# A change to a kernel

A Trainium2 kernel in raw Bass. Each change is traced through the code before it is run; then its result is given, and at the end why.

## The inputs

From the reference program:

~~~python
D_MODEL = 1024
BATCH = 1
SEQ = 512
DEPTH = 1
A_HEADS = 8
A_KV_HEADS = 2
A_HEAD_DIM = 64
WINDOW = 128
BLOCK = 128
N_BUCKETS = 32
MAX_DISTANCE = 128
B_HEADS = 4
B_KEY_DIM = 64
B_VAL_DIM = 128
B_RANK = 16
GATE_TAU = 16.0
CHUNK = 64
N_GROUPS = 4
EXPERTS_PER_GROUP = 8
TOP_K = 2
D_EXPERT = 256
EPS = 1e-6
NEG_INF = -1e30
IN_SPLITS = (
    A_HEADS * A_HEAD_DIM,
    A_KV_HEADS * A_HEAD_DIM,
    A_KV_HEADS * A_HEAD_DIM,
    B_HEADS * B_KEY_DIM,
    B_HEADS * B_KEY_DIM,
    B_HEADS * B_VAL_DIM,
    B_HEADS * B_VAL_DIM,
    B_RANK,
    D_MODEL,
    D_MODEL,
)
IN_WIDTH = sum(IN_SPLITS)
kernel_name = "hybrid_swa_gla_hier_moe_encoder"
_drawn_inputs = setup_inputs
def setup_inputs(seed: int = 0) -> dict:
    key = jax.random.key(seed)
    ks = jax.random.split(key, 22)
    f32 = jnp.float32
    def nrm(k, shape, scale):
        return jax.random.normal(k, shape, f32) * scale
    bk = B_HEADS * B_KEY_DIM
    return {
        "x": nrm(ks[0], (BATCH, SEQ, D_MODEL), 1.0),
        "w_in": nrm(ks[1], (DEPTH, D_MODEL, IN_WIDTH), D_MODEL ** -0.5),
        "rel_bias": nrm(ks[2], (N_BUCKETS, A_HEADS), 0.5),
        "attn_sink": nrm(ks[3], (DEPTH, A_HEADS), 0.5),
        "gla_wr_fwd": nrm(ks[4], (DEPTH, B_RANK, bk), B_RANK ** -0.5),
        "gla_br_fwd": nrm(ks[5], (DEPTH, bk), 0.1),
        "gla_wr_bwd": nrm(ks[6], (DEPTH, B_RANK, bk), B_RANK ** -0.5),
        "gla_br_bwd": nrm(ks[7], (DEPTH, bk), 0.1),
        "gla_norm": 1.0 + nrm(ks[8], (DEPTH, B_VAL_DIM), 0.01),
        "w_branch_a": nrm(ks[9], (DEPTH, A_HEADS * A_HEAD_DIM, D_MODEL), (A_HEADS * A_HEAD_DIM) ** -0.5),
        "w_branch_b": nrm(ks[10], (DEPTH, B_HEADS * B_VAL_DIM, D_MODEL), (B_HEADS * B_VAL_DIM) ** -0.5),
        "w_out": nrm(ks[11], (DEPTH, D_MODEL, D_MODEL), D_MODEL ** -0.5),
        "norm_mix": 1.0 + nrm(ks[12], (DEPTH, D_MODEL), 0.01),
        "norm_ffn": 1.0 + nrm(ks[13], (DEPTH, D_MODEL), 0.01),
        "router_group_w": nrm(ks[14], (DEPTH, D_MODEL, N_GROUPS), D_MODEL ** -0.5),
        "router_group_b": nrm(ks[15], (DEPTH, N_GROUPS), 0.01),
        "router_expert_w": nrm(ks[16], (DEPTH, D_MODEL, N_GROUPS * EXPERTS_PER_GROUP), D_MODEL ** -0.5),
        "router_expert_b": nrm(ks[17], (DEPTH, N_GROUPS * EXPERTS_PER_GROUP), 0.01),
        "expert_w_gate": nrm(ks[18], (DEPTH, N_GROUPS, EXPERTS_PER_GROUP, D_MODEL, D_EXPERT), D_MODEL ** -0.5),
        "expert_w_up": nrm(ks[19], (DEPTH, N_GROUPS, EXPERTS_PER_GROUP, D_MODEL, D_EXPERT), D_MODEL ** -0.5),
        "expert_w_down": nrm(ks[20], (DEPTH, N_GROUPS, EXPERTS_PER_GROUP, D_EXPERT, D_MODEL), D_EXPERT ** -0.5),
        "norm_final": 1.0 + nrm(ks[21], (D_MODEL,), 0.01),
    }
def setup_inputs(seed=0):
    import zlib
    import numpy as np
    out = dict(_drawn_inputs(seed))
    spreads = {}
    factors = {'attn_sink': 28.272,
     'gla_br_bwd': 2.861,
     'gla_norm': 17.917,
     'router_group_b': 44.267,
     'router_expert_b': 14.642,
     'norm_final': 30.056,
     'rel_bias': 2.855,
     'norm_ffn': 4.923}
    for name, (base, spread) in spreads.items():
        noise = np.random.default_rng([zlib.crc32(name.encode()), seed]).standard_normal(out[name].shape)
        drawn = base * np.exp(spread * noise) if base else spread * noise
        out[name] = __import__('jax').numpy.asarray(drawn.astype(out[name].dtype))
    for name, factor in factors.items():
        out[name] = (out[name] * factor).astype(out[name].dtype)
    return out
~~~

## The kernel

This version passes the check below. Parts that the changes do not touch are left out, as marked.

~~~python
import math
from contextlib import ExitStack
import numpy as np
import concourse.bass as bass
from concourse import mybir
F32 = mybir.dt.float32
F32R = mybir.dt.float32r
BF16 = mybir.dt.bfloat16
I32 = mybir.dt.int32
U32 = mybir.dt.uint32
ALU = mybir.AluOpType
ACT = mybir.ActivationFunctionType
AX = mybir.AxisListType.X
P = 128
SEQ = 512
D = 1024
NT = SEQ // P
KC = D // P
HEADS, DH = 8, 64
GRP = 4
# ... lines 21 to 23 left out
GH, GK, GV, RANK = 4, 64, 128, 16
CHUNK = 64
# ... lines 26 to 89 left out
def hybrid_encoder(nc, x, w_in, rel_bias, attn_sink, wr_f, br_f, wr_b, br_b, gla_norm, w_a, w_b, w_out,
# ... lines 91 to 93 left out
    z_dram = nc.dram_tensor("expert_rows", (2 * SEQ, D), F32).ap()
    v_dram = nc.dram_tensor("bias_by_distance", (HEADS, 512), F32).ap()
    ctx = ExitStack()
    with ctx:
# ... lines 98 to 110 left out
        ss3, rstd3 = sb("ss3", [P, NT]), sb("rstd3", [P, NT])
# ... lines 112 to 116 left out
        rs = sb("rs", [P, 8, NT])
# ... lines 118 to 133 left out
        WSLOT = 2 * (3 * D * FE) // P
        PART = WSLOT // 6
        XH, XL = 0, KC * 512
        YA = XL + KC * 512
# ... lines 138 to 146 left out
        at_ = REST
# ... lines 148 to 150 left out
        kl = place_at(at_ + 2 * 512, "k_low", 512, F32R)
        at_ += 3 * 512
        bias = v3(place_at(at_, "bias", HEADS * BAND), BAND)
        at_ += HEADS * BAND
        startup = place_at(at_, "startup", 2048)
        s_sb = v3(place_at(at_, "s_sb", 2 * BAND), BAND)
        at_ += 2 * BAND
        p_sb = v3(place_at(at_, "p_sb", 2 * BAND), BAND)
        at_ += 2 * BAND
        pT = place_at(at_, "pT", 6 * 512)[:, :].rearrange("p (v k n) -> p v k n", v=2, k=3)
        at_ += 6 * 512
        RAWS = 2
        JOBW = KC * GW
        wh1, wl1 = place_at(at_, "w1_high", 2 * JOBW, F32R), place_at(at_ + 2 * JOBW, "w1_low", 2 * JOBW, F32R)
        at_ += 4 * JOBW
        RAW1 = at_
        raw1 = place_at(at_, "w1", RAWS * (JOBW // 2))
        END1 = at_ + RAWS * (JOBW // 2)
        onehot, maskrow = startup[0:BKT, 0:512], startup[0:HEADS, 512:1024]
        relb, vrow = startup[0:BKT, 1700:1700 + HEADS], startup[0:HEADS, 1024:1536]
        g8 = startup[0:KC, 1536:1536 + P]
        at_ = REST
        qdT = v3(place_at(at_, "qdT", GH * 512), 512)
        at_ += GH * 512
        la = v3(place_at(at_, "la", NT * 512), 512)
        la_f = la.rearrange("p t n -> p (t n)")
        at_ += NT * 512
        e12_f = place_at(at_, "e12", 4 * 512)
        e12 = e12_f[:, :].rearrange("p (i j n) -> p i j n", i=2, j=2)
        at_ += 4 * 512
        kend = v3(place_at(at_, "kend", NT * 512), 512)
        kend_f = kend.rearrange("p t n -> p (t n)")
        at_ += NT * 512
        S_all = v3(place_at(at_, "S_all", NT * 512), 512)
        S_f = S_all.rearrange("p t n -> p (t n)")
        at_ += NT * 512
        kiT = v3(place_at(at_, "kiT", 2 * 512), 512)
        at_ += 2 * 512
        st = v3(place_at(at_, "states", NCH * 512), 512)
        at_ += NCH * 512
        sigB0 = place_at(at_, "sig0", 512)
        at_ += 512
        MG = at_
        mg = v3(place_at(at_, "merged", KC * 512), 512)
        at_ += KC * 512
        YB = at_
# ... lines 197 to 203 left out
        at_ = max(at_, END1)
# ... lines 205 to 207 left out
        lnbuf = kend
# ... lines 209 to 211 left out
        x2 = v3(place_at(YB, "x2", NT * D), D)
# ... lines 213 to 223 left out
        assert YA + 2 * WSLOT + PART <= MG
        parts = [[slot01[:, k_ * WSLOT + i_ * PART:k_ * WSLOT + (i_ + 1) * PART] for i_ in range(6)] for k_ in range(2)]
        parts.append([slot2a[:, 0:PART], slot2a[:, PART:2 * PART]]
                     + [slot2b[:, i_ * PART:(i_ + 1) * PART] for i_ in range(3)] + [slot2c[:, :]])
        xg = [place_at(MG + i_ * D, f"xg{i_}", D)[:, :] for i_ in range(3)]
        xgT = v3(place_at(D, "xgT", D), P)
        y_sb = [place_at(a_, n_, D)[:, :] for a_, n_ in ((0, "y0"), (2 * D, "y1"), (MG + 3 * D, "y2"))]
        h_silu, h_sb = place_at(3 * D, "h_silu", FE)[:, :], place_at(3 * D + FE, "h_sb", FE)[:, :]
        hT = v3(place_at(3 * D + 2 * FE, "hT", 2 * P), P)
        zt = place_at(YA, "zt", NT * 2 * D)[:, :].rearrange("p (t w n) -> p t w n", t=NT, w=2)
        gfin = place_at(YA + WSLOT, "gfin", D)[:, :]
        junk3 = place_at(YA + NT * 2 * D, "squares3", D)
        bank = [ctx.enter_context(nc.psum_tensor(f"bank{i}", [P, 512], F32)) for i in range(8)]
        names = """ident_in const_in norm_in onehot_in small_in x_in0 x_in1 x_in2 x_in3 v_out toep_in res_in gffn_in gfin_in
            raw1_in0 raw1_in1 hi_done lo_done w_used raw2_in0 raw2_in1 hi2_done lo2_done w2_used mh_done ml_done
            v_done vrow_done gc_done gcol_done
            mean_done ssA_done ssD_done rstd_done xn_done xT_done xh_done xl_done q_hi q_lo k_hi k_lo tokp_done tok_out
            lg_done mx_done nmx_done exp_done norm_done pt_done ptT_out pv_done ya_hi ya_out
            rt_done rT_out z_done abs_done ln_done la_done dk_done dec_done cum_done ecum_done kd_done kend_done
            gt_done gt_out kt_out sc_done sc_out s_zero u_done u_out st_done o_done o_sq o_rs silu_done gs_done yt_in yt_done yb_hi yb_out
# ... lines 244 to 250 stand in the diff
        raw2_in = [s[f"raw2_in{i}"] for i in range(2)]
        w_rows = w_in.rearrange("(c p) n -> p c n", p=P)
        TOK_ORDER = [0, 3, 1, 2]
        jobs = [("q", 0), ("q", 1), ("k", 0)] + [("tok", g) for g in TOK_ORDER]
        def raw1_view(k):
            v = raw1[:, (k % RAWS) * (JOBW // 2):(k % RAWS + 1) * (JOBW // 2)]
            n = {"q": 256, "k": P, "tok": GW}[jobs[k // 2][0]]
            return v[:, 0:4 * n].rearrange("p (c n) -> p c n", c=4)
        def job_view(w, J):
            n = {"q": 256, "k": P, "tok": GW}[jobs[J][0]]
            at = (J % 2) * JOBW
# ... lines 262 to 317 left out
        def _(sp):
# ... lines 319 to 338 left out
            for k in range(2 * len(jobs)):
# ... lines 340 to 342 left out
                if k >= RAWS:
                    sp.wait_ge(s["lo_done"], k - RAWS + 1)
# ... lines 345 to 353 left out
            def load_unit(u):
                kind, side, j = units[u]
                if u >= 2:
                    sp.wait_ge(s["lo2_done"], u - 1)
# ... lines 358 to 363 left out
                elif side == 0:
                    d4 = dst.rearrange("p (c n) -> p c n", c=4)
                    for kv in range(2):
                        rows = w_a[kv * GRP * DH:(kv + 1) * GRP * DH, 256 * j:256 * (j + 1)]
                        sp.dma_start(d4[kv * DH:(kv + 1) * DH, :, :], rows.rearrange("(g d) n -> d g n", d=DH)).then_inc(to, 16)
# ... lines 369 to 380 left out
            sp.wait_ge(s["lo_done"], 2 * len(jobs))
# ... lines 382 to 384 left out
            sp.wait_ge(s["yt_done"], NT)
            sp.wait_ge(s["yt_in"], NT)
            sp.wait_ge(s["o_sq"], NT)
            sp.wait_ge(s["br_done"], KC)
            sp.dma_start(gffn, norm_ffn.partition_broadcast(P)).then_inc(s["gffn_in"], 16)
            for u in range(FREE, len(units)):
# ... lines 391 to 396 left out
                if 8 <= k < 8 + NT:
                    sp.dma_start(x2[:, k - 8, :], x[(k - 8) * P:(k - 7) * P, :]).then_inc(s["res_in"], 16)
# ... lines 399 to 416 left out
            again = sp.value_load(acti[0:1, (ROUNDS - 1) * PAIRS:(ROUNDS - 1) * PAIRS + 1], min_val=0, max_val=1)
            with sp.If(again > 0):
                done = sp.alloc_register("sp_pairs_done")
                sp.reg_mov(done, 0)
                with sp.Fori(0, ROUNDS - 1) as r:
                    with sp.Fori(0, PAIRS) as j:
                        act_ = sp.value_load(acti[0:1, bass.ds(PAIRS * r + j, 1)], min_val=0, max_val=1)
                        with sp.If(act_ > 0):
                            n = PAIRS + sp.snap(done, min_val=0, max_val=P)
                            load_pair(0, j, lambda m: used(m, n - 1))
                            sp.reg_add(done, done, 1)
            used(2, 13)
            sp.dma_start(gfin, norm_final.partition_broadcast(P)).then_inc(s["gfin_in"], 16)
            sp.wait_ge(s["moe_done"], 1)
            for t in range(NT):
# ... lines 432 to 438 stand in the diff
        def _(pool):
            roots = [0]
            nc.gpsimd.memset(half[:], -0.5).then_inc(s["mean_done"], 1)
            def inverse_root(dst, sums, n):
                nc.gpsimd.tensor_scalar(dst, sums, 1.0 / n, EPS, ALU.mult, ALU.add).then_inc(s["mean_done"], 1)
                roots[0] += 1
                pool.wait_ge(s["mean_done"], roots[0] + 1)
                return nc.gpsimd.tensor_tensor(dst, dst, half[:, 0:dst.shape[1]], ALU.pow)
            for t in range(NT):
                pool.wait_ge(s["ssD_done" if t % 2 else "ssA_done"], t // 2 + 1)
                inverse_root(rstd[:, t:t + 1], ss[:, t:t + 1], D).then_inc(s["rstd_done"], 1)
# ... lines 450 to 454 left out
            for k in sorted(SPLITS.values()):
                pool.wait_ge(s["hi_done"], k + 1)
                pool.wait_ge(s["lo_done"], k)
                for raw, h, l in half_pieces(k):
                    ins = nc.gpsimd.tensor_tensor(l, raw, h.bitcast(F32), ALU.subtract)
                ins.then_inc(s["lo_done"], 1)
            pool.wait_ge(s["exp_done"], NI)
            nc.gpsimd.memset(rT[0:32, :], 1.0).then_inc(s["s_zero"], 1)
            pool.wait_ge(s["pv_done"], NT)
            pool.wait_ge(s["tokp_done"], NGRP * NT)
            for k, zeros in enumerate((S_f, st[0:GK, 0, :], st[GK:P, NCH - 1, :])):
                pool.wait_ge(s["s_zero"], k + 1)
                nc.gpsimd.memset(zeros, 0.0).then_inc(s["s_zero"], 1)
            pool.wait_ge(s["s_zero"], 4)
            for b in range(NT):
                pool.wait_ge(s["ecum_done"], 3 * (b + 1))
                for d in range(2):
                    v = kend[:, b, :].rearrange("p (h d k) -> p h d k", h=GH, d=2)[:, :, d, :]
                    kk = tok[:, b, BK_AT:BV_AT].rearrange("p (h k) -> p h k", h=GH)
                    ins = nc.gpsimd.tensor_tensor(v, v, kk, ALU.mult)
                ins.then_inc(s["kend_done"], 1)
            for b in range(NT):
                pool.wait_ge(s["o_sq"], b + 1)
                inverse_root(ors[:, b, :], oss[:, b, :], GV).then_inc(s["o_rs"], 1)
# ... lines 479 to 487 left out
            def gather(t, n, k, prev):
                if prev:
                    pool.wait_ge(s["xt_done"], 2 * n - 4)
                nc.gpsimd.tensor_copy(gcolm[:, k:k + 1], gtab[:, bass.ds(t, 1)]).then_inc(s["gcolm_done"], 1)
                pool.wait_ge(s["gcolm_done"], n + 1)
                pool.sem_inc(s["pool_step"], 1)
# ... lines 494 to 496 left out
            def scatter(t, n, k):
                pool.wait_ge(s["y_outA"], n + 2)
                nc.gpsimd.tensor_copy(zcol[:, k:k + 1], ztab[:, bass.ds(t, 1)]).then_inc(s["zcol_done"], 1)
                pool.wait_ge(s["y_outD"], n + 2)
                pool.sem_inc(s["pool_step"], 1)
                pool.wait_ge(s["zcol_done"], n + 1)
                pool.sem_inc(s["pool_step"], 1)
                pool.indirect_dma_start(out=z_dram, out_offset=bass.IndirectOffsetOnAxis(ap=zcol[:, k:k + 1], axis=0),
# ... lines 505 to 518 left out
            with pool.If(again > 0):
                done = pool.alloc_register("pool_pairs_done")
                pool.reg_mov(done, 0)
                with pool.Fori(0, ROUNDS - 1) as r:
                    with pool.Fori(0, PAIRS) as j:
                        act_ = pool.value_load(acti[0:1, bass.ds(PAIRS * r + j, 1)], min_val=0, max_val=1)
                        with pool.If(act_ > 0):
                            dv = pool.snap(done, min_val=0, max_val=P)
                            n = PAIRS + dv
                            pool.wait_ge(s["xt_done"], 2 * n)
                            pool.sem_inc(s["pool_step"], 1)
                            gather(PAIRS + PAIRS * r + j, n, 0, False)
                            scatter(PAIRS + PAIRS * r + j, n, 0)
                            pool.wait_ge(s["scattered0"], 16 * dv + 16 * 7)
                            pool.sem_inc(s["pool_step"], 1)
                            pool.reg_add(done, done, 1)
            pool.sem_inc(s["moe_done"], 1)
# ... lines 536 to 541 stand in the diff
            def tr(out_, in_):
                n = in_.shape[0]
                return nc.tensor.transpose(out_, in_, K["ident"][0:n, 0:n])
            THREE = ((0, 0), (0, 1), (1, 0))
            def product(out_, stat, mov, first, last):
                for q_, (a_, b_) in enumerate(THREE):
                    ins_ = mm(out_, stat[a_], mov[b_], start=first and q_ == 0, stop=last and q_ == 2)
                return ins_
            pe.wait_ge(s["ident_in"], 16)
            pe.wait_ge(s["norm_in"], 16)
            tr(bank[KC - 1][:, 0:KC], g8).then_inc(s["gc_done"], 1)
            for t in range(NT):
# ... lines 554 to 560 left out
            for J in range(2):
                for c in range(KC):
                    if J == 0:
                        pe.wait_ge(s["xl_done"], c + 1)
                    if c % 4 == 0:
                        pe.wait_ge(s["lo_done"], 2 * J + c // 4 + 1)
# ... lines 567 to 573 left out
                ins.then_inc(s["w_used"], 1)
# ... lines 575 to 578 left out
            pe.wait_ge(s["lo_done"], 6)
# ... lines 580 to 582 left out
            ins.then_inc(s["w_used"], 1)
            def tok_step(n):
# ... lines 585 to 587 left out
                for c in range(KC):
                    if t == 0 and c % 4 == 0:
                        pe.wait_ge(s["lo_done"], 2 * J + c // 4 + 1)
# ... lines 591 to 596 left out
            def logits(i):
# ... lines 598 to 606 left out
                out_, rows = bank[i % 2][:, 0:P * len(kb)], slice(kv * DH, (kv + 1) * DH)
                qs, ks = slice(b * P, (b + 1) * P), slice(kb[0] * P, (kb[-1] + 1) * P)
                mm(out_, q2[:, h, qs], kh[:, kv, ks], start=True, stop=False)
                mm(out_, q2[rows, h, qs], kl[rows, ks], start=False, stop=True).then_inc(s["lg_done"], 1)
# ... lines 611 to 630 left out
            def gate_or_branch(u):
                kind, side, j = units[u]
                pe.wait_ge(s["lo2_done"], u + 1)
# ... lines 634 to 643 left out
                else:
                    if side == 1 and j == 0:
                        pe.wait_ge(s["yb_out"], NT)
# ... lines 647 to 676 left out
            def whole_decay():
                pe.wait_ge(s["la_done"], NT + 2)
                for b in range(NT):
                    for h in range(GH):
                        at = (h * NT + b) * 2
                        ins_ = mm(bank[TB[1]][:, at:at + 2], la[:, b, h * P:(h + 1) * P], K["ind"], start=True, stop=True)
# ... lines 683 to 685 left out
            def cum(b):
# ... lines 687 to 690 left out
                for o, mats in ((2, ("triF", "triB")), (3, ("exF", "exB"))):
                    for d in range(2):
                        ins = mm(heads(bank[o][:, :], d), K[mats[d]], heads(la[:, b, :], d), start=True, stop=True)
                ins.then_inc(s["cum_done"], 1)
            def turn_qk(b):
                pe.wait_ge(s["kd_done"], 2 * (b + 1))
                if b >= 1:
                    pe.wait_ge(s["gt_out"], b)
                    pe.wait_ge(s["kt_out"], b)
                else:
                    pe.wait_ge(s["dec_done"], 1)
                for w in range(2):
                    for h in range(GH):
                        ins = tr(bank[TB[w]][:, h * P:(h + 1) * P], e12[:, b % 2, w, h * P:(h + 1) * P])
                    ins.then_inc(s["gt_done"], 1)
            def scores(b):
                pe.wait_ge(s["gt_out"], b + 1)
                pe.wait_ge(s["kt_out"], b + 1)
                if b >= 1:
                    pe.wait_ge(s["sc_out"], 2 * b)
                for d in range(2):
# ... lines 712 to 714 left out
                    ins.then_inc(s["sc_done"], 1)
            def updates(b):
# ... lines 717 to 719 left out
                else:
                    pe.wait_ge(s["u_out"], 2 * b)
                for c in range(2):
                    rows = slice(c * CHUNK, (c + 1) * CHUNK)
                    for h in range(GH):
                        ins = mm(bank[2 + c][:, h * GV:(h + 1) * GV], kend[rows, b, h * P:(h + 1) * P],
                                 tok[rows, b, BV_AT + h * GV:BV_AT + (h + 1) * GV], start=True, stop=True)
                    ins.then_inc(s["u_done"], 1)
            def outputs(b):
                pe.wait_ge(s["sc_out"], 2 * (b + 1))
                if b == 0:
                    pe.wait_ge(s["st_done"], 1)
                    pe.wait_ge(s["gt_out"], NT)
                    pe.wait_ge(s["kt_out"], NT)
                if b >= 2:
                    pe.wait_ge(s["yt_in"], b - 1)
# ... lines 736 to 744 left out
                ins.then_inc(s["o_done"], 1)
            def turn_y(b):
                pe.wait_ge(s["yt_in"], b + 1)
                if b == 0:
                    pe.wait_ge(s["sc_out"], 2 * NT)
                if b >= 2:
                    pe.wait_ge(s["yb_out"], b - 1)
                for h in range(GH):
                    ins = tr(bank[SCB[b % 2]][:, h * P:(h + 1) * P], e12[:, b % 2, 0, h * P:(h + 1) * P])
                ins.then_inc(s["yt_done"], 1)
# ... lines 755 to 779 left out
            for c in range(KC - 2):
                pe.wait_ge(s["ml_done"], c + 1)
                pe.wait_ge(s["lo2_done"], NF + c + 1)
# ... lines 783 to 787 left out
            pe.wait_ge(s["ml_done"], KC)
            pe.wait_ge(s["lo2_done"], NF + KC - 1)
            for k in range(NT):
                project(k, KC - 2)
            pe.wait_ge(s["lo2_done"], NF + KC)
# ... lines 793 to 856 left out
            def down(n, slot, loads):
# ... lines 858 to 860 left out
                pe.wait_ge(s["y_outA"], n + 1)
                pe.wait_ge(s["y_outD"], n + 1)
# ... lines 863 to 898 left out
        def _(act):
            A = nc.scalar.activation
            steps = [0]
            def step(ins):
                ins.then_inc(s["act_step"], 1)
# ... lines 904 to 909 left out
            for t in range(0, NT, 2):
                act.wait_ge(s[f"x_in{t}"], 16)
                A(junk[:, :], x_in[:, t, :], ACT.Square, accum_out=ss[:, t:t + 1]).then_inc(s["ssA_done"], 1)
                act.wait_ge(s["ssA_done"], t // 2 + 1)
            act.wait_ge(s["gc_done"], 1)
            A(gcol[:], bank[KC - 1][:, 0:KC], ACT.Copy).then_inc(s["gcol_done"], 1)
            def split_high(k):
                J = k // 2
                act.wait_ge(raw1_in[k % RAWS], raw1_value[k])
                if J == 2 or J == 3 or J == 4:
                    act.wait_ge(s["w_used"], J - 1)
                if J >= 5:
                    act.wait_ge(s["tokp_done"], NT * (J - 4))
                for raw, h, _ in half_pieces(k):
                    ins_ = A(h, raw, ACT.Copy)
                ins_.then_inc(s["hi_done"], 1)
            split_high(0)
            act.wait_ge(s["gcol_done"], 1)
            for c in range(KC):
# ... lines 929 to 931 left out
                A(xh[:, c, :], bank[c][:, :], ACT.Copy, scale=gcol[:, c:c + 1]).then_inc(s["xh_done"], 1)
            for k in (2, 3, 4, 5):
                split_high(k)
            def queries(g):
                for v in range(2):
                    rows = slice(v * DH, (v + 1) * DH)
                    A(q2[rows, v * GRP + g, :], bank[g][rows, :], ACT.Copy, scale=DH ** -0.5).then_inc(s["q_hi"], 1)
            act.wait_ge(s["w_used"], 1)
# ... lines 940 to 943 left out
            act.wait_ge(s["w_used"], 2)
            queries(2)
            queries(3)
            act.wait_ge(s["w_used"], 3)
            for v in range(2):
                for o in (v, 1 - v):
                    A(kh[o * DH:(o + 1) * DH, v, :], bank[4][v * DH:(v + 1) * DH, :], ACT.Copy).then_inc(s["k_hi"], 1)
            split_high(8)
            split_high(9)
            def tok_evac(n):
# ... lines 954 to 957 left out
                A(tok[:, t, g * GW:(g + 1) * GW], bank[5 + n % 2][:, 0:GW], ACT.Copy).then_inc(s["tok_out"], 1)
            for n in range(NT):
                tok_evac(n)
            def exps(i):
# ... lines 962 to 969 left out
                A(esk[:, i % 2:i % 2 + 1], sink[:, h:h + 1], ACT.Exp, bias=nmx[:, i % 2:i % 2 + 1])
                A(p_sb[:, i % 2, 0:n], s_sb[:, i % 2, 0:n], ACT.Exp, bias=nmx[:, i % 2:i % 2 + 1],
                  accum_out=den[:, i % 2:i % 2 + 1]).then_inc(s["exp_done"], 1)
            def pT_evac(i):
# ... lines 974 to 977 left out
                A(pT[:, i // GRP % 2, 0:nk, (i % GRP) * P:(i % GRP + 1) * P],
                  bank[2 + i % 2][:, 0:nk * P].rearrange("p (k n) -> p k n", k=nk), ACT.Copy).then_inc(s["ptT_out"], 1)
            def ya_evac(b):
                act.wait_ge(s["pv_done"], b + 1)
                A(yah[:, :, b * P:(b + 1) * P], bank[4][:, :].rearrange("p (g n) -> p g n", g=GRP), ACT.Copy
                  ).then_inc(s["ya_hi"], 1)
            def split_high2(u):
# ... lines 985 to 987 left out
                A(wh2[:, u % 2, :], raw2[:, u % 2, :], ACT.Copy).then_inc(s["hi2_done"], 1)
            def gate_sigmoid(side, j):
# ... lines 990 to 993 left out
                A(sigB[j % 2][:, :] if side else mg[:, j, :], bank[FB[j % 2]][:, :], ACT.Sigmoid).then_inc(s["sig_done"], 1)
            for i in range(LOOP):
                if i in SPLITS:
                    split_high(SPLITS[i])
                if i == 27:
                    act.wait_ge(s["lo_done"], 2 * len(jobs))
# ... lines 1000 to 1013 left out
            def rT_evac():
                act.wait_ge(s["rt_done"], 1)
                act.wait_ge(s["s_zero"], 1)
                A(rT[0:RANK, :], bank[4][0:RANK, :], ACT.Copy).then_inc(s["rT_out"], 1)
            def absolute(b):
                act.wait_ge(s["la_done"], b + 1)
                A(lnbuf[:, b, :], bank[ZB[b]][:, :], ACT.Abs).then_inc(s["abs_done"], 1)
                if b == NT - 1:
                    act.wait_ge(s["abs_done"], NT)
                    n_ = step(A(lnbuf, lnbuf, ACT.Exp, scale=-1.0))
                    act.wait_ge(s["act_step"], n_)
                    for h in range(2):
                        A(lnbuf[:, 2 * h:2 * h + 2, :], lnbuf[:, 2 * h:2 * h + 2, :], ACT.Ln, bias=1.0).then_inc(s["ln_done"], 1)
            def decays():
                act.wait_ge(s["dk_done"], 1)
                A(dec[:].rearrange("p h n -> p (h n)"), bank[TB[1]][:, 0:GH * NCH], ACT.Exp).then_inc(s["dec_done"], 1)
            def ecums(b):
                act.wait_ge(s["cum_done"], b + 1)
                if b >= 2:
                    act.wait_ge(s["gt_done"], 2 * (b - 1))
                A(e12[:, b % 2, 0, :], bank[2][:, :], ACT.Exp).then_inc(s["ecum_done"], 1)
                A(e12[:, b % 2, 1, :], bank[2][:, :], ACT.Exp, scale=-1.0).then_inc(s["ecum_done"], 1)
                A(kend[:, b, :], bank[3][:, :], ACT.Exp).then_inc(s["ecum_done"], 1)
            def qk_evac(b):
                act.wait_ge(s["gt_done"], 2 * b + 1)
                A(qdT[:, :, b * P:(b + 1) * P], bank[TB[0]][:, :].rearrange("p (h n) -> p h n", h=GH), ACT.Copy,
                  scale=GK ** -0.5).then_inc(s["gt_out"], 1)
                act.wait_ge(s["gt_done"], 2 * b + 2)
                if b >= 2:
                    act.wait_ge(s["sc_done"], 2 * (b - 1))
                A(kiT[:, b % 2, :], bank[TB[1]][:, :], ACT.Copy).then_inc(s["kt_out"], 1)
            def u_evac(b):
                for c in range(2):
                    n = 2 * b + c
                    act.wait_ge(s["u_done"], n + 1)
                    if n < NCH - 1:
                        ins = A(st[0:GK, n + 1, :], bank[2 + c][0:GK, :], ACT.Copy)
                    if n > 0:
                        ins = A(st[GK:P, n - 1, :], bank[2 + c][GK:P, :], ACT.Copy)
                    ins.then_inc(s["u_out"], 1)
            def silu_gate():
                act.wait_ge(s["tok_out"], NGRP * NT)
                g_all = tok[:, :, BG_AT:BG_AT + GH * GV]
                A(g_all, g_all, ACT.Silu).then_inc(s["silu_done"], 1)
            def squares(b):
                act.wait_ge(s["o_done"], b + 1)
                for h in range(GH):
                    ins_ = A(la[:, b, h * GV:(h + 1) * GV], bank[TB[b % 2]][:, h * GV:(h + 1) * GV], ACT.Square,
                             accum_out=oss[:, b, h:h + 1])
                ins_.then_inc(s["o_sq"], 1)
            def yb_high(b):
                act.wait_ge(s["yt_done"], b + 1)
                A(ybh[:, :, b * P:(b + 1) * P], bank[SCB[b % 2]][:, :].rearrange("p (h n) -> p h n", h=GH), ACT.Copy
                  ).then_inc(s["yb_hi"], 1)
            def merged_high(j):
# ... lines 1069 to 1071 left out
                A(mgh[:, j, :], mg[:, j, :], ACT.Copy).then_inc(s["mh_done"], 1)
# ... lines 1073 to 1102 left out
            act.wait_ge(s["ml_done"], KC)
            for i in range(NT + 2):
                if i < NT:
                    act.wait_ge(s["x2_done"], 2 * (i + 1))
                    A(hn_st[:, i, :], x2[:, i, :], ACT.Square, accum_out=ss2[:, i:i + 1]).then_inc(s["ss2_done"], 1)
                if i >= 2:
                    t = i - 2
                    act.wait_ge(s["hT_done"], 2 * t + 1)
                    A(hnT[:, 0:4, t * P:(t + 1) * P], bank[2 * t][:, :].rearrange("p (c n) -> p c n", c=4), ACT.Copy
                      ).then_inc(s["hnT_outA"], 1)
            act.wait_ge(s["rexp_in"], 1)
            A(r4[:, 0, :, 0:NG], r4[:, 0, :, 0:NG], ACT.Exp).then_inc(s["rexp_done"], 1)
            act.wait_ge(s["rexp_in"], 2)
            A(rs[:, 6, :], rs[:, 6, :], ACT.Exp).then_inc(s["rexp_done"], 1)
            def x_evac(n):
                act.wait_ge(s["xt_done"], 2 * n + 1)
                A(xgT[:, 0:4, :], bank[0][:, :].rearrange("p (c n) -> p c n", c=4), ACT.Copy).then_inc(s["xgt_outA"], 1)
            def silu(n):
                act.wait_ge(s["u2_done"], n + 1)
                A(h_silu, bank[2][:, 0:FE], ACT.Silu).then_inc(s["silu2_done"], 1)
            def y_evac(n, k, waits):
# ... lines 1124 to 1126 left out
                A(y_sb[k][:, 0:512], bank[4][:, :], ACT.Copy).then_inc(s["y_outA"], 1)
# ... lines 1128 to 1133 left out
            act.sem_inc(s["y_outA"], 1)
# ... lines 1135 to 1146 left out
                with act.Fori(0, ROUNDS - 1) as r:
                    with act.Fori(0, PAIRS) as j:
                        act_ = act.value_load(acti[0:1, bass.ds(PAIRS * r + j, 1)], min_val=0, max_val=1)
                        with act.If(act_ > 0):
                            dv = act.snap(done, min_val=0, max_val=P)
                            n = PAIRS + dv
                            x_evac(n)
                            silu(n)
                            y_evac(n, 0, dv + 6)
                            act.reg_add(done, done, 1)
            for t in range(NT):
                act.wait_ge(s["f_add"], 2 * (t + 1))
                if t >= 1:
                    act.wait_ge(s["f_ss"], t)
                A(junk3[:, :], x2[:, t, :], ACT.Square, accum_out=ss3[:, t:t + 1]).then_inc(s["f_ss"], 1)
        @block.vector
        def _(dve):
            V = nc.vector
            steps = [0]
            def step(ins):
                ins.then_inc(s["dve_step"], 1)
                steps[0] += 1
                return steps[0]
            def link(ins):
                dve.wait_ge(s["dve_step"], step(ins))
            def bc(ap, n):
                return ap.unsqueeze(len(ap.shape)).to_broadcast(list(ap.shape) + [n])
            def squares(t):
                dve.wait_ge(s[f"x_in{t}"], 16)
                V.tensor_tensor_reduce(junk_d[:, :], x_in[:, t, :], x_in[:, t, :], 1.0, 0.0, ALU.mult, ALU.add,
                                       ss[:, t:t + 1]).then_inc(s["ssD_done"], 1)
                dve.wait_ge(s["ssD_done"], t // 2 + 1)
            def scaled(t):
                dve.wait_ge(s["rstd_done"], t + 1)
                V.tensor_scalar(x_in[:, t, :], x_in[:, t, :], rstd[:, t:t + 1], None, ALU.mult).then_inc(s["xn_done"], 1)
# ... lines 1182 to 1187 left out
            def split_low(k):
                dve.wait_ge(s["hi_done"], k + 1)
                for raw, h, l in half_pieces(k):
                    ins_ = V.tensor_tensor(l, raw, h.bitcast(F32), ALU.subtract)
                ins_.then_inc(s["lo_done"], 1)
            split_low(0)
            dve.wait_ge(s["gcol_done"], 1)
            for c in range(KC):
# ... lines 1196 to 1198 left out
                V.scalar_tensor_tensor(out=xl[:, c, :], in0=bank[c][:, :], scalar=gcol[:, c:c + 1],
                                       in1=xh[:, c, :].bitcast(F32), op0=ALU.mult, op1=ALU.subtract).then_inc(s["xl_done"], 1)
# ... lines 1201 to 1206 left out
            def queries(g):
                for v in range(2):
                    rows, other = slice(v * DH, (v + 1) * DH), slice((1 - v) * DH, (2 - v) * DH)
                    dve.wait_ge(s["q_hi"], 2 * g + v + 1)
                    V.scalar_tensor_tensor(out=q2[other, v * GRP + g, :], in0=bank[g][rows, :], scalar=DH ** -0.5,
                                           in1=q2[rows, v * GRP + g, :].bitcast(F32), op0=ALU.mult, op1=ALU.subtract
# ... lines 1213 to 1219 left out
            for v in range(2):
                rows = slice(v * DH, (v + 1) * DH)
                dve.wait_ge(s["k_hi"], 4)
                V.tensor_tensor(kl[rows, :], bank[4][rows, :], kh[rows, v, :].bitcast(F32), ALU.subtract).then_inc(s["k_lo"], 1)
# ... lines 1224 to 1226 left out
            V.tensor_copy(beforeb[:], K["before"]).then_inc(s["cb_done"], 1)
            V.tensor_copy(onesb[:], K["ones"]).then_inc(s["cb_done"], 1)
            def maxima(i):
# ... lines 1230 to 1243 left out
                V.tensor_scalar(nmx[:, i % 2:i % 2 + 1], mx[:, i % 2:i % 2 + 1], -1.0, None, ALU.mult).then_inc(s["nmx_done"], 1)
            def normalise(i):
# ... lines 1246 to 1250 left out
                V.tensor_scalar(p_sb[:, j, 0:n], p_sb[:, j, 0:n], den[:, j:j + 1], None, ALU.mult).then_inc(s["norm_done"], 1)
# ... lines 1252 to 1255 left out
            def split_low2(u):
                dve.wait_ge(s["hi2_done"], u + 1)
                V.tensor_tensor(wl2[:, u % 2, :], raw2[:, u % 2, :], wh2[:, u % 2, :].bitcast(F32), ALU.subtract
                                ).then_inc(s["lo2_done"], 1)
# ... lines 1260 to 1270 left out
            def below_zero(b):
                dve.wait_ge(s["z_done"], b + 1)
                V.tensor_scalar(la[:, b, :], bank[ZB[b]][:, :], 0.0, None, ALU.min).then_inc(s["la_done"], 1)
            def log_decay():
                dve.wait_ge(s["la_done"], NT)
                for h in range(2):
                    dve.wait_ge(s["ln_done"], h + 1)
                    tiles = la[:, 2 * h:2 * h + 2, :]
                    V.tensor_tensor(tiles, tiles, lnbuf[:, 2 * h:2 * h + 2, :], ALU.subtract).then_inc(s["la_done"], 1)
            def decayed(b):
                for w, at in ((0, BQ_AT), (1, BK_AT)):
# ... lines 1282 to 1284 left out
                    for d in range(2):
                        ins = V.tensor_tensor(o[:, :, d, :], o[:, :, d, :], src, ALU.mult)
                    ins.then_inc(s["kd_done"], 1)
            def masked(b):
                if b == 0:
                    dve.wait_ge(s["s_zero"], 2)
                for d, m in ((0, "triF"), (1, "exF")):
                    dve.wait_ge(s["sc_done"], 2 * b + d + 1)
                    mask = K[m].bitcast(U32).unsqueeze(1).to_broadcast([P, GH, P])
                    if d == 1:
                        dve.wait_ge(s["sc_out"], 2 * b + 1)
                    V.copy_predicated(S_all[:, b, :].rearrange("p (h n) -> p h n", h=GH), mask,
                                      bank[SCB[d]][:, :].rearrange("p (h n) -> p h n", h=GH)).then_inc(s["sc_out"], 1)
            def state_forward(k):
                dve.wait_ge(s["u_out"], k + 1)
                if k == 1:
                    dve.wait_ge(s["dec_done"], 1)
                for h in range(GH):
                    cols = slice(h * GV, (h + 1) * GV)
                    ins_ = V.scalar_tensor_tensor(out=st[0:GK, k + 1, cols], in0=st[0:GK, k, cols], scalar=dec[0:GK, h, k:k + 1],
                                                  in1=st[0:GK, k + 1, cols], op0=ALU.mult, op1=ALU.add)
                link(ins_)
            def state_backward(n):
                if n == NCH - 2:
                    dve.wait_ge(s["u_out"], NCH)
                    dve.wait_ge(s["s_zero"], 4)
                for h in range(GH):
                    cols = slice(h * GV, (h + 1) * GV)
                    ins_ = V.scalar_tensor_tensor(out=st[GK:P, n - 1, cols], in0=st[GK:P, n, cols],
                                                  scalar=dec[GK:P, h, n:n + 1], in1=st[GK:P, n - 1, cols],
                                                  op0=ALU.mult, op1=ALU.add)
                link(ins_)
                if n == 1:
                    V.memset(rs[:, 6, :], 0.0).then_inc(s["st_done"], 1)
            def gate_weights():
                dve.wait_ge(s["silu_done"], 1)
                for b in range(NT):
                    g_all = tok[:, b, BG_AT:BG_AT + GH * GV].rearrange("p (h n) -> p h n", h=GH)
                    ins_ = V.tensor_tensor(g_all, g_all, gn[:].unsqueeze(1).to_broadcast([P, GH, GV]), ALU.mult)
                link(ins_)
            def normed_gla(b):
                dve.wait_ge(s["o_rs"], b + 1)
                if b >= 2:
                    dve.wait_ge(s["yt_done"], b - 1)
                for h in range(GH):
                    cols = slice(h * GV, (h + 1) * GV)
                    ins_ = V.scalar_tensor_tensor(out=e12[:, b % 2, 0, cols], in0=bank[TB[b % 2]][:, cols],
                                                  scalar=ors[:, b, h:h + 1], in1=tok[:, b, BG_AT + h * GV:BG_AT + (h + 1) * GV],
                                                  op0=ALU.mult, op1=ALU.mult)
                ins_.then_inc(s["yt_in"], 1)
            def yb_low(b):
                dve.wait_ge(s["yb_hi"], b + 1)
                V.tensor_tensor(ybl[:, :, b * P:(b + 1) * P], bank[SCB[b % 2]][:, :].rearrange("p (h n) -> p h n", h=GH),
                                ybh[:, :, b * P:(b + 1) * P].bitcast(F32), ALU.subtract).then_inc(s["yb_out"], 1)
            def merge(side, jj):
                for j in (2 * jj, 2 * jj + 1):
# ... lines 1341 to 1344 left out
                    V.tensor_tensor(gated, gated, bank[FB[j % 2]][:, :], ALU.mult).then_inc(s["mul_done"], 1)
# ... lines 1346 to 1349 left out
            def merged_low(j):
                dve.wait_ge(s["mh_done"], j + 1)
                V.tensor_tensor(mgl[:, j, :], mg[:, j, :], mgh[:, j, :].bitcast(F32), ALU.subtract).then_inc(s["ml_done"], 1)
# ... lines 1353 to 1369 left out
                elif name == "ty":
                    yb_low(i)
                elif name == "F":
                    if units[i][0] == "branch":
                        merge(*units[i][1:])
                    split_low2(i + 2)
                    if i == 7:
                        gate_weights()
                    if i == NF - 2:
                        for j in range(KC - 2):
                            merged_low(j)
            for j in range(KC - 2, KC):
                merged_low(j)
            for u in range(NF + 2, len(units)):
                split_low2(u)
            V.memset(rs[:, 7, :], 0.0).then_inc(s["gs_done"], 1)
            def residual(t):
                if t == 0:
                    dve.wait_ge(s["res_in"], 16 * NT)
                for n in range(2):
                    k = 2 * t + n
                    dve.wait_ge(s["wo_done"], k + 1)
                    cols = slice(n * 512, (n + 1) * 512)
                    V.tensor_tensor(x2[:, t, cols], x2[:, t, cols], bank[k][:, :], ALU.add).then_inc(s["x2_done"], 1)
            def normed(t):
                dve.wait_ge(s["rs2_done"], t + 1)
                if t == 0:
                    dve.wait_ge(s["gffn_in"], 16)
                V.scalar_tensor_tensor(out=hn_st[:, t, :], in0=x2[:, t, :], scalar=rstd2[:, t:t + 1], in1=gffn,
                                       op0=ALU.mult, op1=ALU.mult).then_inc(s["hn_done"], 1)
            def router_in(t):
# ... lines 1401 to 1417 left out
            gmax, gsum, v1, v2, key, w1, ex = (rs[:, k, :] for k in (0, 1, 2, 3, 4, 5, 6))
            shifted, g_hot = r4[:, 0, :, 0:NG], r4[:, 1, :, 0:NG]
            chosen, hot1, hot2, tmp8 = r4[:, 2], r4[:, 3], r4[:, 4], r4[:, 5]
            def first_of(oh, values_, top, keys, n):
                link(V.tensor_reduce(top, values_, AX, ALU.max))
                link(V.tensor_tensor(oh, values_, bc(top, n), ALU.is_equal))
                link(V.tensor_tensor(oh, oh, keys.unsqueeze(1).to_broadcast([P, NT, n]), ALU.mult))
# ... lines 1425 to 1430 left out
            link(V.tensor_tensor(prod, e_v, g_hot.unsqueeze(2).to_broadcast([P, NT, NE, NG]), ALU.mult))
            link(V.tensor_reduce(chosen, prod, AX, ALU.add))
            first_of(hot1, chosen, v1, K["key8"], NE)
            link(V.scalar_tensor_tensor(out=chosen, in0=hot1, scalar=-3e38, in1=chosen, op0=ALU.mult, op1=ALU.add))
            first_of(hot2, chosen, v2, K["key8"], NE)
            V.tensor_tensor(ex, v2, v1, ALU.subtract).then_inc(s["rexp_in"], 1)
            for k, oh in enumerate((hot1, hot2)):
                ins = V.tensor_tensor(sel[:, k].rearrange("p t (g i) -> p t g i", g=NG), bc(g_hot, NE),
                                      oh.unsqueeze(2).to_broadcast([P, NT, NG, NE]), ALU.mult)
            link(ins)
            V.tensor_tensor(selb[:], sel[:, 0], sel[:, 1], ALU.add).then_inc(s["selb_done"], 1)
            V.tensor_scalar(root, K["ones"], float(ROOT), None, ALU.mult).then_inc(s["root_done"], 1)
# ... lines 1443 to 1446 left out
            link(V.tensor_tensor(w1, w1, gsum, ALU.mult))
            link(V.reciprocal(wts[:, 0, :], w1))
            link(V.tensor_tensor(wts[:, 1, :], wts[:, 0, :], ex, ALU.mult))
# ... lines 1450 to 1452 left out
            link(V.tensor_tensor(sel[:], sel[:], ra[:].unsqueeze(1).to_broadcast([P, 2, NT, EXPERTS]), ALU.mult))
# ... lines 1454 to 1464 left out
            for k in range(2 * NT):
                V.tensor_scalar(hot[:, k, 0, :], K["iota"], pf[:, 0, k:k + 1], None, ALU.is_equal)
                V.tensor_scalar(hot[:, k, 1, :], K["iota"], pf[:, 1, k:k + 1], K["tokval"][:, k:k + 1],
                                ALU.is_equal, ALU.mult).then_inc(s["hot_done"], 1)
# ... lines 1469 to 1484 left out
            def hidden(n):
                dve.wait_ge(s["silu2_done"], n + 1)
                V.tensor_tensor(h_sb, h_silu, bank[2][:, FE:2 * FE], ALU.mult).then_inc(s["h_done"], 1)
# ... lines 1488 to 1490 left out
            def y_evac(n, k, waits):
# ... lines 1492 to 1494 left out
                V.tensor_copy(y_sb[k][:, 512:1024], bank[5][:, :]).then_inc(s["y_outD"], 1)
# ... lines 1496 to 1501 left out
            dve.sem_inc(s["y_outD"], 1)
# ... lines 1503 to 1513 left out
                with dve.Fori(0, ROUNDS - 1) as r:
                    with dve.Fori(0, PAIRS) as j:
                        act_ = dve.value_load(acti[0:1, bass.ds(PAIRS * r + j, 1)], min_val=0, max_val=1)
                        with dve.If(act_ > 0):
                            dv = dve.snap(done, min_val=0, max_val=P)
                            n = PAIRS + dv
                            x_evac(n)
                            hidden(n)
                            h_evac(n)
                            y_evac(n, 0, dv + 6)
                            dve.reg_add(done, done, 1)
            def final_add(t):
                dve.wait_ge(s[f"z{t}"], 16)
                for w in range(2):
                    V.scalar_tensor_tensor(out=x2[:, t, :], in0=zt[:, t, w, :], scalar=wts[:, w, t:t + 1], in1=x2[:, t, :],
                                           op0=ALU.mult, op1=ALU.add).then_inc(s["f_add"], 1)
                    if w == 0:
                        dve.wait_ge(s["f_add"], 2 * t + 1)
# ... lines 1532 to 1544 stand in the diff
def layout(name, a):
    a = np.ascontiguousarray(a)
    if name.startswith("expert_w"):
        return a.reshape((EXPERTS,) + a.shape[3:])
    if name in ("rel_bias", "norm_final"):
        return a
    return a.reshape(a.shape[1:])
def kernel(**inputs):
    import concourse.bacc as bacc
    from concourse.bass_utils import run_bass_kernel_spmd as run
    nc = bacc.Bacc("TRN2", target_bir_lowering=False, num_devices=1)
    onehot, mask = bias_constants()
# ... lines 1557 to 1563 left out
~~~

## The check

Each version is built for the chip and then run in the instruction-level simulator with its race detector on. The run must end, and the outputs must be finite and agree with the reference within bounds. A version can fail by a data race, a semaphore race, a deadlock, NaN or inf, wrong values, a read of memory that it has not written, or a refusal by the build. The simulator fills memory that was never written with NaN and refuses most reads of bytes that still belong to an earlier tile. The race detector takes semaphore waits and drains, with what follows from them, as order. Queue order serves between TensorE's matmuls and transposes, except in the row-tile case below; on another engine it does not order a compute instruction's write after an earlier compute instruction's read, whatever the distance. It also counts as data races, when nothing orders them, two engines on one PSUM bank and 32-partition quadrant, reads included; two matmuls from different row tiles of one tiling mode into one bank and quadrant; and two Pool instructions in which different Q7 cores both read or both write the same 16 partitions, the cores being counted from each operand's start partition. A wait on an engine's compute instruction covers its earlier compute instructions. Most reads of SBUF or PSUM bytes last written under another tensor's name are refused, padding included.

## Change 1, to the kernel above

~~~diff
--- before.py
+++ after.py
@@ -244,7 +244,7 @@
             gate_done br_done sig_done mul_done merged out_used wo_done x2_done ss2_done rs2_done hn_done hn_out
             hT_done hnT_outA hnT_outD rl_done rl_out rexp_in rexp_done selb_done cb_done rank_done hot_done root_done tab_done cnt_done tabs_done act_done
             xg_zero zcol_done gathered0 gathered1 gathered2 xt_done xgt_outA xgt_outD gate_in0 gate_in1 gate_in2 up_in0 up_in1 up_in2 down_in0 down_in1 down_in2 g_done u2_done silu2_done h_done ht_done hTs_done dn_done
-            y_outA y_outD scattered0 scattered1 scattered2 gcolm_done moe_done z0 z1 z2 z3 f_add f_ss f_rs f_done out_done dve_step act_step pool_step""".split()
+            y_outA y_outD scattered0 scattered1 scattered2 gcolm_done moe_done z0 z1 z2 z3 f_add f_ss f_rs f_done f_last out_done dve_step act_step pool_step""".split()
         s = {n: sem(n) for n in names}
         m_in = [[s[f"{m}{k}"] for m in ("gate_in", "up_in", "down_in")] for k in range(3)]
         raw1_in = [s[f"raw1_in{i}"] for i in range(RAWS)]
@@ -432,7 +432,7 @@
                 sp.dma_start(zt[:, t], z_dram[2 * P * t:2 * P * (t + 1), :].rearrange("(p w) n -> p w n", w=2)
                              ).then_inc(s[f"z{t}"], 16)
             for t in range(NT):
-                sp.wait_ge(s["f_done"], t + 1)
+                sp.wait_ge(*((s["f_done"], t + 1) if t < NT - 1 else (s["f_last"], 1)))
                 sp.dma_start(out[t * P:(t + 1) * P, :], x2[:, t, :]).then_inc(s["out_done"], 16)
             sp.wait_ge(s["out_done"], 16 * NT)
         @block.gpsimd
@@ -536,6 +536,12 @@
             for t in range(NT):
                 pool.wait_ge(s["f_ss"], t + 1)
                 inverse_root(rstd3[:, t:t + 1], ss3[:, t:t + 1], D).then_inc(s["f_rs"], 1)
+                if t < NT - 1:
+                    if t == 0:
+                        pool.wait_ge(s["gfin_in"], 16)
+                    pool.wait_ge(s["f_rs"], t + 1)
+                    nc.gpsimd.scalar_tensor_tensor(out=x2[:, t, :], in0=x2[:, t, :], scalar=rstd3[:, t:t + 1], in1=gfin,
+                                                   op0=ALU.mult, op1=ALU.mult).then_inc(s["f_done"], 1)
         @block.tensor
         def _(pe):
             mm = nc.tensor.matmul
@@ -1532,13 +1538,11 @@
             def final_norm(t):
                 dve.wait_ge(s["f_rs"], t + 1)
                 V.scalar_tensor_tensor(out=x2[:, t, :], in0=x2[:, t, :], scalar=rstd3[:, t:t + 1], in1=gfin,
-                                       op0=ALU.mult, op1=ALU.mult).then_inc(s["f_done"], 1)
+                                       op0=ALU.mult, op1=ALU.mult).then_inc(s["f_last"], 1)
             dve.wait_ge(s["gfin_in"], 16)
-            for t in range(NT + 1):
-                if t < NT:
-                    final_add(t)
-                if t >= 1:
-                    final_norm(t - 1)
+            for t in range(NT):
+                final_add(t)
+            final_norm(NT - 1)
 _INS = ["x", "w_in", "rel_bias", "attn_sink", "gla_wr_fwd", "gla_br_fwd", "gla_wr_bwd", "gla_br_bwd", "gla_norm",
         "w_branch_a", "w_branch_b", "w_out", "norm_mix", "norm_ffn", "router_group_w", "router_group_b",
         "router_expert_w", "router_expert_b", "expert_w_gate", "expert_w_up", "expert_w_down", "norm_final"]
~~~

### Trace

1. The diff, hunk by hunk.
 - Names: adds semaphore `f_last`.
 - SP tail: the store of tile t waits on `f_done` at t+1 for t = 0..2, and on `f_last` at 1 for t = 3.
 - Pool tail: after `inverse_root` for t < 3 there is a wait on `gfin_in` (t = 0 only), a wait on `f_rs` at t+1, and a new Pool `scalar_tensor_tensor` in place on `x2[:, t, :]`, reading `rstd3[:, t:t+1]` and `gfin` and incrementing `f_done`.
 - DVE tail: `final_norm` increments `f_last`; the loop is now four `final_add`s and then `final_norm(3)` alone.

2. Names hunk. Does one more semaphore exceed the chip's supply? The printed lines of `names` hold 14, 12, 4, 14, 10, 12, 18, 12, 16, 24 and, before the change, 19 names, 155 in all. The new total is 156. The Trainium skill's overview page gives 256 semaphores per NeuronCore, of which some are reserved.

3. SP hunk. The expression `*((s["f_done"], t + 1) if t < NT - 1 else (s["f_last"], 1))` unpacks a two-tuple in either branch, so each call has a semaphore and a value. With NT = 4 the waits are f_done 1, 2, 3 and f_last 1. The Pool branch `if t < NT - 1` runs for t = 0, 1, 2 and gives f_done three increments; `final_norm(NT - 1)` gives f_last one. All values can be reached, and each semaphore has one incrementing engine. Pool order makes f_done's value n mean tiles 0..n-1, since a wait on an engine's compute instruction covers its earlier compute instructions.

4. Pool hunk, trip t = 0, semaphores. `pool.wait_ge(s["f_ss"], 1)`; then `inverse_root` issues a tensor_scalar into `rstd3[:, 0:1]` with an increment of `mean_done`, waits for `roots[0] + 1`, and issues the pow, which increments `f_rs` to 1. The new wait `f_rs >= 1` then stands between the pow's write and the new read of `rstd3[:, 0:1]`. The GPSIMD page warns that consecutive Pool instructions are not a barrier between cores; here that semaphore wait is explicit, so the read after write is closed.

5. Same trip, tile data. Who last touched `x2[:, 0, :]`? DVE's second `final_add` takes `f_add` to 2. ACT waits `f_add >= 2`, reads the tile in `A(junk3[:, :], x2[:, t, :], ACT.Square, ...)` and increments `f_ss`. Pool waits `f_ss >= 1`. Thus both DVE writes and the ACT read are complete before Pool overwrites the tile. The two DVE adds themselves are separated by `dve.wait_ge(s["f_add"], 2 * t + 1)`, unchanged.

6. Does DVE now run ahead into a tile that Pool holds? Taking t = 1: while Pool normalises tile 0, DVE adds into `x2[:, 1, :]`, a different 1024-column range, and reads `zt[:, 1]`. `final_add(3)` likewise touches tile 3 only. Pool never writes tile 3. Distinct bytes throughout.

7. `gfin`: bytes and order. WSLOT = 2·3·1024·256/128 = 12288. `zt` covers YA..YA+8192, `junk3` YA+8192..YA+9216, `gfin` YA+12288..YA+13312. ACT's writes of `junk3` therefore miss `gfin`. `gfin` is written by the SP load under that name, incrementing `gfin_in` by 16, and Pool waits for 16 before its first read. Trips 1 and 2 need no new wait, since Pool has already seen it. Nothing printed rewrites `gfin` afterwards.

8. Trips t = 1 and 2 on Pool. `inverse_root` for column t+1 writes `rstd3[:, t+1:t+2]` while the preceding scalar_tensor_tensor may still read column t. Could this be a write after an earlier read? The bytes differ by column, and `half` is only read. Do different Q7 cores read the same partitions? Every operand starts at partition 0 (`x2`, `gfin` and `rstd3` all full height), so core k always serves 16k..16k+15.

9. Last trip on Pool, t = 3: `inverse_root` only, `f_rs` reaches 4. DVE's `final_norm(3)` waits `f_rs >= 4`, which follows f_ss 4, hence f_add 8 and the ACT read. Its in-place write on tile 3 is ordered after both, including DVE's own adds, and `rstd3[:, 3:4]` is written by then. DVE has also waited `gfin_in` before the loop.

10. Waits removed on DVE. The earlier loop waited `f_rs` 1 and 2 between adds, and 3 after the last add. Did those protect anything else? `final_add(t)` has its own `dve.wait_ge(s[f"z{t}"], 16)`, and `wts` is constant here. The Pool's waits now carry the ordering for tiles 0..2.

11. Deadlock. `final_add` waits on z loads and its own count; ACT waits on f_add and its own f_ss; Pool waits on f_ss, gfin_in and its own f_rs; SP issued the gfin and z loads before its output waits. SP's wait on f_done comes after those loads in its program. The chain runs forward only, with no edge back from f_done or f_last to a compute engine.

12. Output stores. SP issues the store of tile t after f_done t+1 or f_last 1; no later instruction writes that tile, and `out_done` still ends at 64.

13. Legality of a Pool scalar_tensor_tensor. All operands (`x2`, `gfin`, `rstd3`) are fp32 in SBUF, so the bar on Pool touching PSUM is not met. The ops are mult and mult. The compiler quadrant check needs equal start partitions; all start at 0. The Trainium skill does not list this instruction for Pool nor refuse it, so some doubt remains about the build. DVE and Pool contention for the shared port only delays.

14. Values. `(x2 * rstd3) * gfin` is the same formula in the same order; fp32 mult on Pool leaves at most rounding differences, far below usual bounds.

15. Weighing. No unordered access, unreachable wait or unwritten read was found. The riskiest access is Pool's in-place write of `x2[:, t, :]` after ACT's square and DVE's add; `pool.wait_ge(s["f_ss"], t + 1)` closes it, with `pool.wait_ge(s["f_rs"], t + 1)` closing the scalar. The remaining risk is the builder's view of the Pool instruction. A pass is forecast.

Verdict before the run: it passes the check (chance of passing: 77 in 100).

### Result

The version was refused by the build.

~~~text
ValueError: I-755: Engine Pool is invalid for TensorScalarPtr instruction. Must be DVE. A scalar_tensor_tensor runs only on the Vector engine (DVE), and the compiler refuses the program. Use nc.vector.scalar_tensor_tensor
  line 1565, in kernel: hybrid_encoder(nc, *args, out)
  line 438, in hybrid_encoder: @block.gpsimd
  line 543, in _: nc.gpsimd.scalar_tensor_tensor(out=x2[:, t, :], in0=x2[:, t, :], scalar=rstd3[:, t:t + 1], in1=gfin,
~~~

## Trying a fix

The build refuses the call at line 543 with I-755: a TensorScalarPtr instruction made by `scalar_tensor_tensor` must run on DVE. Line 438 is the `@block.gpsimd` decorator and line 1565 the call of `hybrid_encoder`. The change set this off by moving the tail's scaling to `nc.gpsimd`; step 13 cleared memory, dtypes and start partitions, and left only a doubt about the engine. Every other printed `scalar_tensor_tensor` is on `V`. The repair must keep tiles 0 to 2 on Pool with instructions it accepts. Pool already runs `tensor_tensor`, so two multiplies do it: by `rstd3` broadcast over D columns, then by `gfin`. The second reads the first's output, so a wait must separate them. `f_done` can count both, two per tile, and then SP's waits must double.

~~~diff
--- before.py
+++ after.py
@@ -433,5 +433,5 @@
                              ).then_inc(s[f"z{t}"], 16)
             for t in range(NT):
-                sp.wait_ge(*((s["f_done"], t + 1) if t < NT - 1 else (s["f_last"], 1)))
+                sp.wait_ge(*((s["f_done"], 2 * (t + 1)) if t < NT - 1 else (s["f_last"], 1)))
                 sp.dma_start(out[t * P:(t + 1) * P, :], x2[:, t, :]).then_inc(s["out_done"], 16)
             sp.wait_ge(s["out_done"], 16 * NT)
@@ -541,6 +541,8 @@
                         pool.wait_ge(s["gfin_in"], 16)
                     pool.wait_ge(s["f_rs"], t + 1)
-                    nc.gpsimd.scalar_tensor_tensor(out=x2[:, t, :], in0=x2[:, t, :], scalar=rstd3[:, t:t + 1], in1=gfin,
-                                                   op0=ALU.mult, op1=ALU.mult).then_inc(s["f_done"], 1)
+                    nc.gpsimd.tensor_tensor(x2[:, t, :], x2[:, t, :], rstd3[:, t:t + 1].to_broadcast([P, D]),
+                                            ALU.mult).then_inc(s["f_done"], 1)
+                    pool.wait_ge(s["f_done"], 2 * t + 1)
+                    nc.gpsimd.tensor_tensor(x2[:, t, :], x2[:, t, :], gfin, ALU.mult).then_inc(s["f_done"], 1)
         @block.tensor
         def _(pe):
~~~

Pool now issues only `tensor_tensor`, which the passing kernel already used there. `f_done` rises to 6, with Pool waits at 1, 3 and 5 and SP waits at 2, 4 and 6, so each store follows both multiplies. The product order is unchanged and no space is added. The new risk is the form of the zero-step broadcast of a `[P, 1]` slice on Pool, or a second fault that the refusal hid; both seem small. Chance of passing: 88 in 100.

The patched version passed the check.

The run confirms that Pool's `tensor_tensor` takes the zero-step broadcast and that doubled `f_done` waits hold; the patched version was not run on a chip. The patch cures the fault and keeps the change, giving up the single fused pass for two multiplies with a wait between them. The forecast's "Pool now issues only `tensor_tensor`" is false: `inverse_root` still issues `nc.gpsimd.tensor_scalar`.

## Why change 1 failed

The rule is the builder's and comes from its message: a `scalar_tensor_tensor` belongs to the Vector engine alone. It concerns engine and instruction, so no wait, start partition or operand placement can satisfy it on Pool. Before the change `final_norm` issued this product as `V.scalar_tensor_tensor` for all four tiles, and that protected these lines. Tile 3 still does so.

On a chip. The build refuses this version, so no program exists and nothing reaches a chip.

The trace in hindsight. Step 13 went wrong. It passed the Pool instruction on SBUF placement, fp32 operands and matching start partitions, with some doubt left about the build. Operand legality was taken for instruction legality. The partition comparison it leans on is given for the Vector engine's instructions and does not decide what Pool accepts.

The printed code gave a hint, not proof: every printed `scalar_tensor_tensor` before the change is issued as `V.`, while the printed Pool arithmetic is `tensor_tensor` and `tensor_scalar` with constants. Even the two-step `inverse_root` stays within those forms. The refusal itself had to be known as a builder rule. Step 15 did name the builder's view of this instruction as the remaining risk, but still forecast a pass.

The counts in steps 2, 3 and 7 hold on recount: 155 names before the change, 156 after, `f_done` reaching 3, WSLOT 12288 and `gfin` clear of `junk3`. Change 1 itself never ran. The patched version, which keeps its waits on `f_ss`, `f_rs` and `gfin_in` and takes `f_done` to 6, passed the race and deadlock checks.

To carry over. When a change moves an instruction to another engine, check that the engine accepts that very instruction before tracing its waits. Here `scalar_tensor_tensor` is accepted on the Vector engine and refused on Pool, whatever its operands' dtype, memory or start partition.
